# A change to a kernel

A Trainium2 kernel in raw Bass. Each change is traced through the code before it is run; then its result is given, and at the end why.

## The inputs

From the reference program:

~~~python
D_MODEL = 1024
BATCH = 1
SEQ = 256
DEPTH = 2
HEAD_DIM = 64
N_MIXERS = 2
DSW_GROUPS = ((128, 1), (512, 4), (2048, 16))
DSW_N_GROUPS = len(DSW_GROUPS)
DSW_HEADS_PER_GROUP = D_MODEL // (2 * HEAD_DIM)
DSW_HEADS = DSW_N_GROUPS * DSW_HEADS_PER_GROUP
DSW_OUT_WIDTH = DSW_HEADS_PER_GROUP * HEAD_DIM
MOBA_HEADS = D_MODEL // HEAD_DIM
MOBA_BLOCK = 256
MOBA_TOPK = 3
MOBA_Q_CHUNK = 32
D_FF = 4 * D_MODEL
REL_BUCKETS = 32
REL_MAX_DISTANCE = 2048
BIAS_HEADS = max(DSW_HEADS, MOBA_HEADS)
N_A_LAYERS = (DEPTH + 1) // 2
N_B_LAYERS = DEPTH // 2
EPS = 1e-6
NEG = -1e30
SCALE = HEAD_DIM ** -0.5
CTX_LEN = 256
GRID_W = 64
ROPE_THETA = 10000.0
QBLK = 128
A_HEADS = (D_MODEL // 2) // HEAD_DIM
A_KV_HEADS = A_HEADS // 4
A_WIDTH = A_HEADS * HEAD_DIM
B_WIDTH = D_MODEL - A_WIDTH
CONV_WIDTH = 31
AB_IN = A_WIDTH + 2 * A_KV_HEADS * HEAD_DIM + 2 * B_WIDTH
C_HEADS = (D_MODEL // 2) // HEAD_DIM
C_KV_HEADS = C_HEADS // 4
C_WIDTH = C_HEADS * HEAD_DIM
WINDOW = 128
def setup_inputs(seed=0):
    out = dict(first_inputs(seed))
    for name, value in second_inputs(seed + 1).items():
        if name != "x":
            out[name + "_2"] = value
    return out
def setup_inputs(seed=0):
    import zlib
    import numpy as np
    out = dict(_drawn_inputs(seed))
    spreads = {}
    factors = {'norm_mix': 4.647,
     'norm_ffn': 3.232,
     'a_q_gain': 8.0,
     'a_k_gain': 8.0,
     'b_q_gain': 8.0,
     'b_k_gain': 8.0,
     'ctx_2': 3.723,
     'mod_b_2': 2.802,
     'ln1_g_2': 8.0,
     'ln2_g_2': 5.759,
     'q_norm_a_2': 8.0,
     'k_norm_a_2': 8.0,
     'conv_b_2': 8.0,
     'conv_ln_g_2': 8.0,
     'conv_ln_b_2': 8.0,
     'q_norm_c_2': 8.0,
     'k_norm_c_2': 22.826,
     'sink_c_2': 8.0,
     'pool_scale_2': 8.0,
     'rt_grp_b_2': 8.0,
     'rt_exp_b_2': 8.0}
    for name, (base, spread) in spreads.items():
        noise = np.random.default_rng([zlib.crc32(name.encode()), seed]).standard_normal(out[name].shape)
        drawn = base * np.exp(spread * noise) if base else spread * noise
        out[name] = jnp.asarray(drawn.astype(out[name].dtype))
    for name, factor in factors.items():
        out[name] = (out[name] * factor).astype(out[name].dtype)
    return out
~~~

## The kernel

This version passes the check below. Parts that the changes do not touch are left out, as marked.

~~~python
from contextlib import ExitStack
import numpy as np
import concourse.bass as bass
from concourse import mybir
def Record(**fields):
    return type("Record", (), fields)
F32, I32, U32 = mybir.dt.float32, mybir.dt.int32, mybir.dt.uint32
ALU, ACT, AX = mybir.AluOpType, mybir.ActivationFunctionType, mybir.AxisListType.X
P = 128
D = 1024
KD = D // P
SEQ = CTX = 256
# ... lines 13 to 30 left out
NE = EG * EPG
CAP = 64
# ... lines 33 to 35 left out
RING = 6
TILE = 4096
def blocks_most(tokens):
    return (2 * tokens + NE * (CAP - 1)) // CAP
OVER = blocks_most(SEQ + CTX) - NE
# ... lines 41 to 50 left out
def shape_constants():
# ... lines 52 to 55 left out
    parts["slot"] = np.tile(np.arange(CAP), (P, 1))
    parts["block"] = np.tile(np.arange(NB), (P, 1))
    parts["expert"] = np.tile(np.arange(NE), (P, 1))
    parts["group"] = np.tile(np.arange(NE) // EPG, (P, 1))
    parts["over"] = np.tile(np.repeat(np.arange(OVER), NE), (P, 1))
# ... lines 61 to 90 left out
    q = np.arange(P)[:, None, None] + P * np.arange(2)[None, :, None]
    k = np.arange(SEQ + CTX)[None, None, :]
    window = np.where((abs(q - k) <= WINDOW) | (k >= SEQ), 0.0, NEG).astype(np.float32)
    band = np.zeros((SEQ, len(POOLS), SEQ), np.float32)
    for g, w in enumerate(POOLS):
        lo = np.clip(pos - w // 2, 0, SEQ)
        hi = np.clip(pos - w // 2 + w, 0, SEQ)
        inside = (pos[:, None] >= lo[None, :]) & (pos[:, None] < hi[None, :])
        band[:, g, :] = inside / (hi - lo).astype(np.float32)[None, :] - np.eye(SEQ)
    band = band.reshape(2, P, len(POOLS), SEQ).transpose(1, 0, 2, 3).reshape(P, -1)
    return table, diag, rope, window, np.ascontiguousarray(band.astype(np.float32))
VEC = {}
_row = 0
for _name, _rows in (("norm_mix", 16), ("norm_ffn", 16), ("ln1_g_2", 16), ("ln2_g_2", 16), ("conv_b_2", 4),
                     ("conv_ln_g_2", 4), ("conv_ln_b_2", 4), ("pool_scale_2", 4), ("c_2", 8), ("c_ctx_2", 8),
                     ("a_q_gain", 1), ("a_k_gain", 1), ("b_q_gain", 1), ("b_k_gain", 1),
                     ("q_norm_a_2", 1), ("k_norm_a_2", 1), ("q_norm_c_2", 1), ("k_norm_c_2", 1)):
    VEC[_name] = _row
    _row += _rows
VROWS = _row
N_VLOADS = len(VEC) + 8
ARENA = 19352
class Ring:
    def __init__(self):
        self.used, self.next = [0] * RING, 0
    def tiles(self, n, trips=1):
        slots = [(self.next + i) % RING for i in range(n)]
        per = [slots.count(s) for s in range(RING)]
        out = [Record(slot=s, first=self.used[s] + slots[:i].count(s), per=per[s])
               for i, s in enumerate(slots)]
        for s in range(RING):
# ... lines 122 to 127 stand in the diff
    def __call__(self, ins):
        ins.then_inc(self.sem, 1)
        self.n += 1
    def wait(self):
        self.eng.wait_ge(self.sem, self.n)
def build(nc, ins, out):
    ctx = ExitStack()
    with ctx:
        ctx.enter_context(nc.allow_non_contiguous_dma("column tiles of the weights, bias diagonals, vectors"))
        def sb(name, shape, dt=F32):
            return ctx.enter_context(nc.sbuf_tensor(name, shape, dt))
        def sem(name):
            return ctx.enter_context(nc.semaphore(name))
        def sems(stage, names):
            return Record(**{n: sem(f"{stage}_{n}") for n in names.split()})
        kinds, counts = {}, {}
        def shared(kind, **totals):
            if kind not in kinds:
                kinds[kind] = (sems(kind, " ".join(totals)), {n: 0 for n in totals})
            sem_set, base = kinds[kind]
            before = Record(**base)
            for n, total in totals.items():
                base[n] += total
            return sem_set, before
        def dram(name, shape):
            return nc.dram_tensor(name, shape, F32, kind="Internal").ap()
        ring = sb("ring", [P, RING, TILE])
        hx = sb("hx", [P, 2, D])
        xn = sb("xn", [P, 2, D])
        n_const = max(b for _, b in CONST.values())
        const = sb("const", [P, n_const])
# ... lines 159 to 176 left out
            assert off + n <= ARENA, (off, n)
            a = arena[:, off:off + n]
            if len(shape) == 2:
                return a.rearrange("p (a b) -> p a b", a=shape[0])
            if len(shape) == 3:
                return a.rearrange("p (a b c) -> p a b c", a=shape[0], b=shape[1])
            return a
        XT = area(0, KD, SEQ + CTX)
        XL = area(0, KD, SEQ)
        def vcol(name, i=0, n=1):
            return vec[:, VEC[name] + i:VEC[name] + i + n]
        def w8(tile, n=BANK):
            return ring[:, tile.slot, 0:KD * n].rearrange("p (k n) -> p k n", k=KD)
        def w4(tile):
            return ring[:, tile.slot, :].rearrange("p (k n) -> p k n", k=4)
        bias_a = dram("bias_a", (A_HEADS, P, SEQ))
        bias_b = dram("bias_b", (B_HEADS, P, SEQ))
        tokens_d = dram("tokens_d", (SEQ + CTX, D))
        rows_d = dram("rows_d", (SEQ + CTX, 4, D))
        mod_d = dram("mod_d", (2, 2, 6 * D))
        R = Ring()
        T_aqkv = R.tiles(9)
        T_awo = R.tiles(1)
        T_ffn = [None, None]
        T_bqkv = T_bwo = None
        for l in range(2):
            head = R.tiles(5)
            body = R.tiles(8, trips=2)
            tail = R.tiles(7)
            T_ffn[l] = Record(head=head, body=body, tail=tail)
            if l == 0:
# ... lines 208 to 216 stand in the diff
            return i * tile.per + tile.first
        def tile_full(eng, tile, i=0):
            eng.wait_ge(full[tile.slot], (use(tile, i) + 1) * 16)
        def tile_used(eng, tile, i=0):
            eng.wait_ge(used[tile.slot], use(tile, i) + 1)
        s_const, s_x = sem("const_loaded"), sem("x_loaded")
        s_set = sem("silu_zeroed_ones_set")
        s_vrows, s_vT, s_vec, s_silu = sem("vec_rows_loaded"), sem("vec_transposed"), sem("vec_ready"), sem("silu_ready")
        s_diag, s_brow, s_bsb, s_bd = sem("diag_loaded"), sem("bias_rows"), sem("bias_rows_ready"), sem("bias_stored")
        def norm_stage(src, dst, gain, shift, ready):
            s, b = shared("norm", squares=2, root=2, inverse=2, norm=2, turned=4, out=8)
            return Record(src=src, dst=dst, gain=gain, shift=shift, ready=ready, s=s, b=b,
                           turned=(s.turned, b.turned + 4), done=[(s.out, b.out + 8)],
                           read=[(s.norm, b.norm + 2), (s.squares, b.squares + 2)])
        def at(eng, *events):
            for s, v in events:
                eng.wait_ge(s, v)
        def pe_norm(pe, n):
            for t in range(2):
                pe.wait_ge(n.s.norm, n.b.norm + t + 1)
                for k in range(KD):
                    col = (k % 2) * SEQ + t * P
                    mm = pe.transpose(PS[:, k // 2, col:col + P], xn[:, t, k * P:(k + 1) * P], ident)
                    if t == 1 and k % 2:
                        mm.then_inc(n.s.turned, 1)
        def root(act, dst, total, n):
            return act.activation(dst, total, ACT.Sqrt, bias=C("eps"), scale=1.0 / n)
        def act_norm(act, n, table_ready=()):
            for s, v in n.ready:
                act.wait_ge(s, v)
            for t in range(2):
# ... lines 248 to 279 left out
        def qkv_stage(src, units, normed, squares, rotated=None):
# ... lines 281 to 284 left out
            q = Record(src=src, units=units, normed=normed, squares=squares, rotated=rotated,
                        s=s, b=b)
            products = n_qk = n_v = 0
            for u, unit in enumerate(units):
                unit.first = u == 0 or units[u - 1].tile is not unit.tile
                unit.last = u == len(units) - 1 or units[u + 1].tile is not unit.tile
                if unit.last:
                    unit.done = (used[unit.tile.slot], unit.tile.first + 1)
# ... lines 293 to 305 left out
        def unit(tile, t, width=BANK, qk=None, v=None, v_src=0):
            return Record(tile=tile, t=t, width=width, qk=qk, v=v, v_src=v_src)
        def heads(n, dst, gain=None, rope=None, dup=1):
            return Record(n=n, dst=dst, gain=gain, rope=rope, dup=dup, pairs=n * dup // 2)
        def pe_qkv(pe, q):
            waiting = None
            for u, w in enumerate(q.units):
                if w.first:
# ... lines 314 to 333 left out
        def act_qkv(act, q):
            waiting = []
            for u, w in enumerate(q.units):
# ... lines 337 to 363 left out
        def dve_qkv(dve, q):
            rotate = counts.setdefault("rotate", Count(dve, q.s.rotate))
            for u, w in enumerate(q.units):
# ... lines 367 to 401 left out
        def attention(steps, ready, biased, bufs):
# ... lines 403 to 405 left out
            a = Record(steps=steps, ready=ready, s=s, b=b, biased=biased, **bufs)
# ... lines 407 to 409 left out
        def pe_attention(pe, a):
            at(pe, *a.ready)
            for i in range(len(a.steps) + 3):
# ... lines 413 to 430 left out
                if 0 <= j < len(a.steps):
# ... lines 432 to 435 left out
                    for b, v in enumerate(vs):
# ... lines 437 to 516 left out
        def turn_stage(src, dst, tiles, width, ready):
            parts = [(t, c) for t in range(tiles) for c in range(width // BANK)]
            s, b = shared("turn", turned=len(parts), out=len(parts))
            return Record(src=src, dst=dst, parts=parts, ready=ready, s=s, b=b,
                           done=[(s.out, b.out + len(parts))])
        def pe_turn(pe, x):
            at(pe, *x.ready)
            for n, (t, c) in enumerate(x.parts):
# ... lines 525 to 530 left out
        def act_turn(act, x):
            for n, (t, c) in enumerate(x.parts):
# ... lines 533 to 535 left out
        def proj_stage(src, units, ready):
            n = len(units)
            s, b = shared("project", product=n - len({id(w.tile) for w in units}),
                          gated=n * (units[0].gate is not None), added=n)
            products = 0
            for u, w in enumerate(units):
                if u == len(units) - 1 or units[u + 1].tile is not w.tile:
                    w.done = (used[w.tile.slot], w.tile.first + 1)
# ... lines 544 to 546 left out
            return Record(src=src, units=units, s=s, b=b, ready=ready, done=[(s.added, b.added + n)])
        def pe_proj(pe, x):
            at(pe, *x.ready)
            for u, w in enumerate(x.units):
# ... lines 551 to 553 left out
                for i, (k, rhs) in enumerate(w.terms):
# ... lines 555 to 557 left out
        def dve_proj(dve, x):
            for u, w in enumerate(x.units):
                at(dve, w.done)
                src = PS[:, u % 8, :]
                if w.gate is not None:
                    dve.tensor_tensor(gated(u), src, w.gate, ALU.mult).then_inc(x.s.gated, 1)
# ... lines 564 to 568 left out
        def ffn_stage(l, tiles, ready):
# ... lines 570 to 572 left out
            return Record(l=l, t=tiles, ready=ready, s=s, b=b, done=[(s.added, b.added + 4)],
# ... lines 574 to 577 left out
        def pe_ffn(pe, f):
            s, b0 = f.s, f.b
            def w1(tile, j, i=0):
                tile_full(pe, tile, i)
                for b in range(2):
                    if not isinstance(j, int) or j:
# ... lines 584 to 589 left out
                    mm.then_inc(used[tile.slot] if b else s.w1, 1)
            def w2(tile, j, half, i=0, first=False, last=False):
                tile_full(pe, tile, i)
                pe.wait_ge(s.hidden, b0.hidden + 2 * (j + 1))
                for t in range(2):
                    for h in range(2):
                        for c in range(4):
                            mm = pe.matmul(PS[:, 4 + 2 * t + h, :], hiddenT[:, half, c, t * P:(t + 1) * P],
                                           w4(tile)[:, c, h * BANK:(h + 1) * BANK],
                                           start=first and c == 0, stop=last and c == 3)
                mm.then_inc(used[tile.slot], 1)
            def mod_sums(r, half, tiles, i):
                pe.wait_ge(s.mod_step, b0.mod_step + 2 * MOD_STEPS * (r + 1))
                for tile in tiles:
                    tile_used(pe, tile, i)
# ... lines 605 to 610 left out
            w1(T.head[0], 0)
            w1(T.head[1], 1)
            w2(T.head[4], 0, 0, first=True)
            mod_sums(0, 0, T.head[2:4], 0)
            with pe.Fori(0, 2) as i:
                for h in range(2):
                    j = 2 * i + h + 1
                    w1(T.body[4 * h], j + 1, i)
                    w2(T.body[4 * h + 3], j, 1 - h, i)
                    mod_sums(j, 1 - h, T.body[4 * h + 1:4 * h + 3], i)
            w1(T.tail[0], FF_TILES - 2)
            w2(T.tail[3], FF_TILES - 3, 1)
            mod_sums(FF_TILES - 3, 1, T.tail[1:3], 0)
            w1(T.tail[4], FF_TILES - 1)
            w2(T.tail[5], FF_TILES - 2, 0)
            w2(T.tail[6], FF_TILES - 1, 1, last=True)
        def ffn_tile(T, j):
            if j < 2:
                return T.head[j], 0
            return (T.body[4 * (j % 2)], (j - 2) // 2) if j < FF_TILES - 2 else (T.tail[4 * (j % 2)], 0)
        def mod_tiles(T, r):
            if r == 0:
                return T.head[2:4], 0
            return (T.body[4 * ((r - 1) % 2) + 1:][:2], (r - 1) // 2) if r < MOD_N // 2 - 1 else (T.tail[1:3], 0)
        def act_ffn(act, f):
            s, b0 = f.s, f.b
            for j in range(FF_TILES):
                tile, i = ffn_tile(f.t, j)
                for b in range(2):
                    if b:
                        tile_used(act, tile, i)
# ... lines 642 to 646 left out
        def dve_ffn(dve, f):
            s, b0 = f.s, f.b
            def hidden_out(j):
                for b in range(2):
                    dve.wait_ge(s.relu, b0.relu + 2 * j + b + 1)
                    dve.tensor_tensor(hiddenT[:, j % 2, 2 * b:2 * b + 2, :].rearrange("p a b -> p (a b)"),
                                      relu[:, b, :], relu[:, b, :], ALU.mult).then_inc(s.hidden, 1)
            def mod_part(r, b, tile, i, ks):
                base = b0.mod_step + (2 * r + b) * MOD_STEPS
                for k in ks:
                    for v in range(2):
# ... lines 658 to 663 left out
                        ins.then_inc(used[tile.slot] if n == MOD_STEPS else s.mod_step, 1)
# ... lines 665 to 670 left out
            for r in range(MOD_N // 2):
# ... lines 672 to 678 left out
                hidden_out(r)
# ... lines 680 to 682 left out
            hidden_out(FF_TILES - 2)
            mod_row(MOD_N // 2 - 1)
            hidden_out(FF_TILES - 1)
            tile_used(dve, f.t.tail[6])
# ... lines 687 to 718 left out
        def causal_steps(n_heads, groups, q_pair0, k_pair0, v, o, per_tile, bias_base):
            steps = []
            for h in range(n_heads):
                for t in range(2):
# ... lines 723 to 735 left out
                    steps.append(Record(scores=scores, values=values, width=groups * keys, bias=bias,
# ... lines 737 to 742 left out
        pr_a = proj_stage(ot_a, [
            Record(tile=T_awo[0], t=t, terms=[(k, w4(T_awo[0])[:, k, h * BANK:(h + 1) * BANK]) for k in range(4)],
                    res=hx[:, t, h * BANK:(h + 1) * BANK], gate=None) for t in range(2) for h in range(2)],
# ... lines 746 to 762 left out
        pr_b = proj_stage(ot_b, [
            Record(tile=T_bwo[h], t=t, terms=[(k, w8(T_bwo[h])[:, k, :]) for k in range(8)],
                    res=hx[:, t, h * BANK:(h + 1) * BANK], gate=None) for h in range(2) for t in range(2)],
# ... lines 766 to 768 left out
        def pe_moe(pe, m):
# ... lines 770 to 792 left out
                                   start=(n == 0), stop=(n == 2 * T - 1))
                mm.then_inc(s.ids, 1)
            pe.wait_ge(s.routed, b0.routed + 2)
            at(pe, (s.token_copied, T))
            extra = pe.value_load(m.regs[0:1, OVER:OVER + 1], min_val=0, max_val=m.over)
            def turn_x(u, done):
                for k in range(KD):
                    mm = pe.matmul(PS[:, 4 + u, k * CAP:(k + 1) * CAP],
                                   Xg[0:CAP, u, :].rearrange("p (m k) -> p k m", k=KD)[:, k, :],
                                   ident[0:CAP, 0:CAP], start=True, stop=True, is_transpose=k > 0)
                mm.then_inc(done, 1)
            def gate_up(u, gate, up, gate_done, up_done):
                xT = XgT[:, u, :].rearrange("p (k c) -> p k c", k=KD)
                for k in range(KD):
                    g = pe.matmul(PS[0:CAP, u, :], xT[:, k, :], w8(gate)[:, k, :], start=(k == 0), stop=(k == KD - 1))
                    if k == KD - 1:
                        g.then_inc(gate_done, 1) if gate_done is not None else None
                    h = pe.matmul(PS[CAP:P, u, :], xT[:, k, :], w8(up)[:, k, :], start=(k == 0), stop=(k == KD - 1))
                h.then_inc(up_done, 1)
            def turn_h(done):
                for k in range(4):
                    mm = pe.matmul(PS[:, 6, k * CAP:(k + 1) * CAP],
                                   hid[CAP:P, :].rearrange("p (m k) -> p k m", k=4)[:, k, :], ident[CAP:P, CAP:P],
                                   start=True, stop=True, is_transpose=k > 0)
                mm.then_inc(done, 1)
            def down(u, tile, done):
                for k in range(4):
                    for h in range(2):
                        mm = pe.matmul(PS[h * CAP:(h + 1) * CAP, 2 + u, :], hidT[:, k, :],
                                       w4(tile)[:, k, h * BANK:(h + 1) * BANK], start=(k == 0), stop=(k == 3))
                mm.then_inc(done, 1)
# ... lines 824 to 837 stand in the diff
                down(u, dn, used[dn.slot])
# ... lines 839 to 867 stand in the diff
                    pe.wait_ge(o.full, (i + 1) * 48)
                    gate_up(0, gate, up, None, o.step)
                    pe.wait_ge(o.step, i * STEPS + HIDDEN)
                    turn_h(o.step)
                    pe.wait_ge(o.step, i * STEPS + H_OUT)
                    down(0, dn, o.down)
                    pe.wait_ge(o.step, i * STEPS + Y_COPIED)
        def combine_order(T):
            return (2, 3, 0, 1)[4 - T:] if T == 4 else (0, 1)
        def act_moe(act, m):
            s, b0, T = m.s, m.b, m.tiles
            for t in range(T):
                act.wait_ge(s.token_turned, b0.token_turned + t + 1)
                if t >= 2:
                    act.wait_ge(s.token_stored[t % 2], b0.token_stored0 + 16)
                act.copy(xn[:, t % 2, :], PS[:, 2 * (t % 2):2 * (t % 2) + 2, :].rearrange("p a b -> p (a b)"))\
                   .then_inc(s.token_copied, 1)
                act.wait_ge(s.token_copied, b0.token_copied + t + 1)
                act.dma_start(tokens_d[t * P:(t + 1) * P, :], xn[:, t % 2, :]).then_inc(s.token_stored[t % 2], 16)
            act.wait_ge(s.group_top, b0.group_top + 1)
            for t in range(T):
                act.activation(m.gexp[:, t, :], m.logits[:, t, 0:EG], ACT.Exp, bias=m.ngtop[:, t:t + 1],
                               accum_out=m.gsum[:, t:t + 1]).then_inc(s.group_exp, 1)
            act.wait_ge(s.expert_gap, b0.expert_gap + 1)
            act.activation(m.ratio, m.gap, ACT.Exp).then_inc(s.expert_exp, 1)
            act.wait_ge(s.routed, b0.routed + 2)
            extra = act.value_load(m.regs[0:1, OVER:OVER + 1], min_val=0, max_val=m.over)
            act.sem_inc(s.y_copied, 2)
            def x_out(u, done):
                act.copy(XgT[:, u, :], PS[:, 4 + u, :]).then_inc(done, 1)
            def swish_gate(u, done):
# ... lines 899 to 926 stand in the diff
                    act.wait_ge(o.step, i * STEPS + X_TURNED)
                    x_out(0, o.step)
                    act.wait_ge(o.step, i * STEPS + GATE_UP)
                    swish_gate(0, o.step)
                    act.wait_ge(o.down, i + 1)
                    act.wait_ge(s.y_stored[0], b0.y_stored0 + NE // 2 * 16)
                    y_out(0, o.step)
                    act.wait_ge(o.y_stored, (i + 1) * 16)
            act.wait_ge(s.weights_ready, b0.weights_ready + 1)
            for n, t in enumerate(combine_order(T)):
                act.wait_ge(s.fetched[n], (b0.fetched0, b0.fetched2)[n // 2] + 16)
                act.activation(fetched[:, n, 0, :], fetched[:, n, 0, :], ACT.Copy, scale=m.wts[:, 0, t:t + 1])\
                   .then_inc(s.weighted, 1)
        def dve_moe(dve, m):
            s, b0, T, n = m.s, m.b, m.tiles, 2 * m.tiles
            step = counts.setdefault("routing", Count(dve, s.dve))
            def do(ins):
                step(ins)
                step.wait()
            def over(a, shape, *axes):
                for x in axes:
                    a = a.unsqueeze(x)
                return a.to_broadcast(shape)
            def flat(a):
                return a.rearrange("p a b -> p (a b)")
            dve.memset(m.prefix[:, 0, :], 0.0)
            do(dve.memset(m.g8, NEG))
            dve.wait_ge(s.logits, b0.logits + 1)
            dve.wait_ge(s.weights, b0.weights + 64)
            do(dve.tensor_tensor(m.logits, PS[:, 4, 0:T * (EG + NE)].rearrange("p (t e) -> p t e", t=T),
                                 over(m.rb, [P, T, EG + NE], 1), ALU.add))
# ... lines 958 to 964 left out
            do(dve.tensor_tensor(m.masked, over(C("group"), shape, 1), over(m.gsel, shape, 2), ALU.not_equal))
# ... lines 966 to 973 left out
            do(dve.tensor_tensor(hot, over(C("expert"), [P, n, NE], 1), over(flat(m.esel), [P, n, NE], 2),
# ... lines 975 to 1000 left out
            do(dve.tensor_tensor(tmp, hot, over(m.before, [P, n, NE], 1), ALU.mult))
            do(dve.tensor_reduce(flat(m.start), tmp, AX, ALU.add))
            pos, start, turn, spill = flat(m.pos), flat(m.start), flat(m.turn_no), flat(m.spill)
            blk, slot, esel = flat(m.blk), flat(m.slot), flat(m.esel)
# ... lines 1005 to 1012 left out
            do(dve.scalar_tensor_tensor(slot, turn, -float(CAP), pos, ALU.mult, ALU.add))
            dve.tensor_tensor(m.slot_hot, over(C("slot"), [P, n, CAP], 1), over(slot, [P, n, CAP], 2),
                              ALU.is_equal).then_inc(s.placed, 1)
            do(dve.tensor_tensor(m.blk_hot, over(C("block"), [P, n, NB], 1), over(blk, [P, n, NB], 2),
                                 ALU.is_equal))
            for j in range(2):
                part = m.blk_hot[:, j * T:(j + 1) * T, :]
                ins = dve.tensor_tensor(part, part, over(C("token")[:, 4 * j:4 * j + T], [P, T, NB], 2), ALU.mult)
                if j:
                    ins.then_inc(s.placed, 1)
            r = slice(0, 1)
            do(dve.tensor_tensor(m.full_before[r], over(through[r], [1, OVER, NE], 1),
                                 C("over")[r].rearrange("p (b e) -> p b e", b=OVER), ALU.is_le))
            do(dve.tensor_reduce(m.regsf[r, 0:OVER], m.full_before[r], AX, ALU.add))
            do(dve.tensor_scalar(m.regsf[r, 0:OVER], m.regsf[r, 0:OVER], float(NE - 1), None, ALU.min))
            do(dve.tensor_copy(m.regsf[r, OVER:OVER + 1], through[r, NE - 1:NE]))
            dve.tensor_copy(m.regs[r], m.regsf[r]).then_inc(s.routed, 1)
            def code(rows):
                do(dve.tensor_scalar(m.empty[rows], PS[rows, 7, 0:NB], 0.0, float(NOWHERE), ALU.is_equal, ALU.mult))
                do(dve.scalar_tensor_tensor(m.code[rows], PS[rows, 7, 0:NB], -1.0, m.empty[rows], ALU.add, ALU.add))
            dve.wait_ge(s.ids, b0.ids + 1)
            code(slice(0, CAP))
            dve.tensor_scalar(m.idx[0:CAP, :], m.code[0:CAP, :], 0.25, None, ALU.mult).then_inc(s.routed, 1)
            dve.wait_ge(s.routed, b0.routed + 2)
            dve.wait_ge(s.ids, b0.ids + 2)
            code(slice(CAP, P))
            dve.tensor_scalar(m.row[:, :], m.code[:, :], 2.0, C("half"), ALU.mult, ALU.add).then_inc(s.row_known, 1)
            dve.wait_ge(s.expert_exp, b0.expert_exp + 1)
            dve.wait_ge(s.group_exp, b0.group_exp + T)
            do(dve.scalar_tensor_tensor(m.den, m.ratio, 1.0, m.gsum, ALU.add, ALU.mult))
            do(dve.reciprocal(m.wts[:, 0, :], m.den))
            do(dve.tensor_tensor(m.wts[:, 1, :], m.wts[:, 0, :], m.ratio, ALU.mult))
            dve.sem_inc(s.weights_ready, 1)
            extra = dve.value_load(m.regs[0:1, OVER:OVER + 1], min_val=0, max_val=m.over)
            def hidden(u, done):
                dve.tensor_tensor(hid[CAP:P, :], PS[CAP:P, u, :], swish[CAP:P, :], ALU.mult).then_inc(done, 1)
            def h_out(done):
                dve.tensor_copy(hidT.rearrange("p a b -> p (a b)"), PS[:, 6, 0:4 * CAP]).then_inc(done, 1)
# ... lines 1051 to 1071 stand in the diff
                    dve.wait_ge(o.step, i * STEPS + SWISH)
                    dve.wait_ge(o.step, i * STEPS + GATE_UP)
                    hidden(0, o.step)
                    dve.wait_ge(o.step, i * STEPS + H_TURNED)
                    h_out(o.step)
            dve.wait_ge(second[m.l].s.gate2, second[m.l].b.gate2 + 16 * (T // 2))
            for n, t in enumerate(combine_order(T)):
                res, rows = (hx, cx)[t // 2][:, t % 2, :], fetched[:, n]
                dve.wait_ge(s.weighted, b0.weighted + n + 1)
                do(dve.scalar_tensor_tensor(rows[:, 1, :], rows[:, 1, :], m.wts[:, 1, t:t + 1], rows[:, 0, :],
                                            ALU.mult, ALU.add))
                do(dve.tensor_tensor(rows[:, 1, :], rows[:, 1, :], gates[:, t // 2, :], ALU.mult))
                dve.tensor_tensor(res, res, rows[:, 1, :], ALU.add).then_inc(s.combined, 1)
        def pool_moe(pool, m):
            s, b0, T = m.s, m.b, m.tiles
            pool.dma_start(m.rw[:, :, 0:EG], ins["rt_grp_w_2"][m.l].rearrange("(k p) e -> p k e", p=P))\
                .then_inc(s.weights, 16)
            pool.dma_start(m.rw[:, :, EG:], ins["rt_exp_w_2"][m.l].rearrange("(k p) e -> p k e", p=P))\
                .then_inc(s.weights, 16)
            pool.dma_start(m.rb[:, 0:EG], ins["rt_grp_b_2"][m.l:m.l + 1, :].to_broadcast([P, EG]))\
                .then_inc(s.weights, 16)
            pool.dma_start(m.rb[:, EG:], ins["rt_exp_b_2"][m.l:m.l + 1, :].to_broadcast([P, NE]))\
                .then_inc(s.weights, 16)
            pool.memset(Xg[0:CAP], 0.0).then_inc(s.cleared, 1)
            for u in range(2):
                pool.wait_ge(s.token_stored[u], b0.token_stored0 + 16 * (T // 2))
            pool.wait_ge(s.routed, b0.routed + 2)
            extra = pool.value_load(m.regs[0:1, OVER:OVER + 1], min_val=0, max_val=m.over)
            def gather(u, blk, done):
                pool.indirect_dma_start(out=Xg[0:CAP, u, :], out_offset=None, in_=tokens_d,
                                        in_offset=bass.IndirectOffsetOnAxis(ap=m.idx[0:CAP, blk:blk + 1], axis=0),
# ... lines 1103 to 1110 left out
            for e in range(NE + 4):
# ... lines 1112 to 1115 left out
                if e >= 4:
                    if e == 4:
                        pool.wait_ge(s.row_known, b0.row_known + 1)
                    pool.wait_ge(s.y_copied, b0.y_copied + e - 1)
                    scatter(e % 2, e - 4, s.y_stored[e % 2])
            pool.wait_ge(s.x_turned, b0.x_turned + NE)
            o = m.o
            for i in range(m.over):
                with pool.If(extra > i):
                    gather(0, NE + i, o.gathered)
                    pool.wait_ge(o.step, i * STEPS + Y_COPIED)
                    scatter(0, NE + i, o.y_stored)
                    pool.wait_ge(o.y_stored, (i + 1) * 16)
            for u in range(2):
                pool.wait_ge(s.y_stored[u], b0.y_stored0 + NE // 2 * 16)
            pool.sem_inc(s.stored, 1)
        def fetch_rows(sp, m):
            sp.wait_ge(m.s.stored, m.b.stored + 1)
            for n, t in enumerate(combine_order(m.tiles)):
                sp.dma_start(fetched[:, n, :, :], rows_d[t * P:(t + 1) * P, 0:2, :]).then_inc(m.s.fetched[n], 16)
# ... lines 1136 to 1154 left out
        second = [Record(l=l) for l in range(2)]
# ... lines 1156 to 1178 left out
        def grouped_steps(tiles, o, keys_of, bias_of, sink_of):
            steps = []
            for h in range(8):
                half, pair, kv = slice((h % 2) * HD, (h % 2) * HD + HD), h // 2, h // 4
                for t in range(tiles):
                    k0, k1 = keys_of(t)
                    steps.append(Record(
# ... lines 1186 to 1203 left out
        def out_units(T, tiles):
            return [Record(tile=T[h], t=t, terms=[(k, w8(T[h])[:, k, :]) for k in range(8)],
                            res=(hx, cx)[t // 2][:, t % 2, h * BANK:(h + 1) * BANK],
                            gate=gates[:, t // 2, h * BANK:(h + 1) * BANK])
# ... lines 1208 to 1240 left out
        def moe_stage(l, tiles, T):
            m = Record(l=l, tiles=tiles, T=T, over=blocks_most(tiles * P) - NE)
            m.blocks = NE + m.over
            T2, E = tiles // 2 * 16, NE // 2 * 16
            m.s, m.b = shared("moe", token_turned=tiles, token_copied=tiles, token_stored0=T2, token_stored1=T2,
                              weights=64, logits=1, dve=0, group_top=1, group_exp=tiles, expert_gap=1, expert_exp=1,
                              picked=1, rank=1, placed=2, ids=2, routed=2, row_known=1, cleared=1, gathered0=E, gathered1=E,
                              x_turned=NE, xT=NE, swish=NE, hidden=NE, h_turned=NE, hT=NE, y_copied=NE + 2,
                              y_stored0=E, y_stored1=E, stored=1, combined=tiles,
                              fetched0=16, fetched1=16, fetched2=8 * (tiles - 2), fetched3=8 * (tiles - 2),
                              weighted=tiles, weights_ready=1)
            m.o = sems(f"over{l}", "full down gathered step y_stored")
            m.done = [(m.s.combined, m.b.combined + tiles)]
            m.s.gathered, m.s.y_stored = (m.s.gathered0, m.s.gathered1), (m.s.y_stored0, m.s.y_stored1)
# ... lines 1255 to 1274 left out
            m.spill, m.blk, m.slot = take(2, tiles), take(2, tiles), take(2, tiles)
# ... lines 1276 to 1282 left out
        moes = [moe_stage(0, 4, T_moe[0]),
                moe_stage(1, 2, T_moe[1])]
# ... lines 1285 to 1300 left out
        def _(sp):
            def load(tile, src, i=0):
                assert tile.first or isinstance(i, int)
                if tile.first:
                    sp.wait_ge(used[tile.slot], use(tile, i))
                kk, n = src.shape[1], src.shape[2]
                sp.dma_start(ring[:, tile.slot, 0:kk * n].rearrange("p (k n) -> p k n", k=kk), src)\
                    .then_inc(full[tile.slot], 16)
            def columns(w, n, width=BANK):
                c = slice(n, n + width) if isinstance(n, int) else bass.ds(n, width)
                return w[:, c].rearrange("(k p) n -> p k n", p=P)
            def ffn_loads(l, T):
                w1, w2, mw = ins["ffn_w1"][l], ins["ffn_w2"][l], ins["mod_w_2"][l]
                def rows(j):
                    c = slice(j * BANK, (j + 1) * BANK) if isinstance(j, int) else bass.ds(j * BANK, BANK)
                    return w2[c, :].rearrange("(k p) n -> p k n", p=P)
                load(T.head[0], columns(w1, 0))
                def one_pass(tiles, r, i=0):
                    load(tiles[0], columns(w1, (r + 1) * BANK), i)
                    load(tiles[1], columns(mw, 2 * r * BANK), i)
                    load(tiles[2], columns(mw, (2 * r + 1) * BANK), i)
                    load(tiles[3], rows(r), i)
                one_pass(T.head[1:5], 0)
                with sp.Fori(0, 2) as i:
                    for h in range(2):
                        one_pass(T.body[4 * h:4 * h + 4], 2 * i + h + 1, i)
                one_pass(T.tail[0:4], MOD_N // 2 - 1)
                load(T.tail[4], columns(w1, (FF_TILES - 1) * BANK))
                load(T.tail[5], rows(FF_TILES - 2))
                load(T.tail[6], rows(FF_TILES - 1))
            sp.dma_start(hx[:, :, :], ins["x"][0].rearrange("(t p) d -> p t d", p=P)).then_inc(s_x, 16)
            sp.dma_start(const[:, :], ins["shape_table"]).then_inc(s_const, 16)
            load(T_aqkv[0], columns(ins["a_w_qkv"][0], 0))
            sp.wait_ge(s_diag, 32)
            for n in range(1, 9):
                load(T_aqkv[n], columns(ins["a_w_qkv"][0], n * BANK))
            load(T_awo[0], ins["a_w_o"][0].rearrange("(k p) n -> p k n", p=P))
            ffn_loads(0, T_ffn[0])
            for n in range(6):
                load(T_bqkv[n], columns(ins["b_w_qkv"][0], n * BANK))
            for n in range(2):
                load(T_bwo[n], columns(ins["b_w_o"][0], n * BANK))
            ffn_loads(1, T_ffn[1])
            ab, cd = ins["w_in_ab_2"][0], ins["w_in_cd_2"][0]
            load(T_ab[0], columns(ab, 0))
            load(T_ab[1], columns(ab, 512, 256))
            load(T_ab[2], columns(ab, 768))
            load(T_ab[3], columns(ab, 1280))
            for n in range(2):
                load(T_abo[n], columns(ins["w_out_ab_2"][0], n * BANK))
            def expert(w, l, e, k):
                return w[l, bass.ds(e, 1), :, :].rearrange("a (p k) n -> p (a k) n", k=k)
# ... lines 1353 to 1372 stand in the diff
            moe_loads(moes[0])
            fetch_rows(sp, moes[0])
            load(T_cd[0], columns(cd, 0))
            load(T_cd[1], columns(cd, 512, 256))
            load(T_cd[2], columns(cd, 768))
            for n in range(2):
                load(T_cdo[n], columns(ins["w_out_cd_2"][0], n * BANK))
            moe_loads(moes[1])
            fetch_rows(sp, moes[1])
        @block.tensor
        def _(pe):
            pe.wait_ge(s_const, 16)
            pe_norm(pe, n_a1)
            pe.wait_ge(s_vrows, 16 * N_VLOADS)
            pe.transpose(PS[:, 4, 0:VROWS], vrows, ident[0:VROWS, 0:VROWS]).then_inc(s_vT, 1)
            pe.wait_ge(s_diag, 32)
            pe.matmul(PS[0:A_HEADS, 5, 0:TOEP], table, diag[:, 0:TOEP], start=True, stop=True).then_inc(s_brow, 1)
            at(pe, *n_a1.done, (s_bsb, 2), (s_vec, 1))
            pe_qkv(pe, q_a)
            pe_attention(pe, at_a)
            pe_turn(pe, tn_a)
            pe_proj(pe, pr_a)
            pe_norm(pe, n_a2)
            pe.wait_ge(s_silu, 2)
            pe_ffn(pe, f_a)
            pe_norm(pe, n_b1)
            at(pe, *n_b1.done)
            pe_qkv(pe, q_b)
            pe_attention(pe, at_b)
            pe_turn(pe, tn_b)
            pe_proj(pe, pr_b)
# ... lines 1404 to 1423 left out
            for c in range(4):
                if c >= 2:
                    pe.wait_ge(s_glu.out, c - 1)
                for n, tile in enumerate(T_ab[2:4]):
# ... lines 1428 to 1432 left out
                    mm.then_inc(used[tile.slot] if c == 3 else s_glu.product, 1)
# ... lines 1434 to 1483 left out
        def _(act):
# ... lines 1485 to 1502 left out
            for j, name in enumerate(("c_2", "c_ctx_2")):
# ... lines 1504 to 1520 left out
            for c in range(4):
                at(act, (used[T_ab[3].slot], T_ab[3].first + 1) if c == 3 else (s_glu.product, 2 * c + 2))
# ... lines 1523 to 1525 left out
            at(act, (s_glu.out, 4), (s_conv.w_ready, 1), (used[T_ab[3].slot], T_ab[3].first + 1))
# ... lines 1527 to 1565 left out
        def _(dve):
# ... lines 1567 to 1624 left out
            for c in range(4):
                dve.wait_ge(s_glu.sigmoid, c + 1)
                at(dve, (used[T_ab[2].slot], T_ab[2].first + 1) if c == 3 else (s_glu.product, 2 * c + 1))
# ... lines 1628 to 1633 left out
            at(dve, (used[T_ab[3].slot], T_ab[3].first + 1))
# ... lines 1635 to 1677 left out
        def _(pool):
# ... lines 1679 to 1683 left out
            def bias_tiles(a, rows, n, heads_each, head_step, steps_each):
                for i in range(n):
# ... lines 1686 to 1689 left out
                    first = i * (1 if head_step > 1 else heads_each)
                    src = rows[first:first + head_step * (heads_each - 1) + 1:head_step].rearrange("g p k -> p g k")
# ... lines 1692 to 1698 left out
            def rope_loads(L, q_name, k_name):
                pool.dma_start(rope_src.rearrange("p a b -> p (a b)"), ins["shape_rope"]).then_inc(L.s.rope_loaded, 16)
                for v, name in enumerate((q_name, k_name)):
# ... lines 1702 to 1718 left out
            at(pool, (used[T_ab[3].slot], T_ab[3].first + 1))
# ... lines 1720 to 1757 left out
    ins = {name: nc.dram_tensor(name, a.shape, mybir.dt.from_np(a.dtype), kind="ExternalInput").ap()
           for name, a in arrays.items()}
# ... lines 1760 to 1762 left out
~~~

## The check

Each version is built for the chip and then run in the instruction-level simulator with its race detector on. The run must end, and the outputs must be finite and agree with the reference within bounds. A version can fail by a data race, a semaphore race, a deadlock, NaN or inf, wrong values, a read of memory that it has not written, or a refusal by the build. The simulator fills memory that was never written with NaN and refuses most reads of bytes that still belong to an earlier tile.

## Change 1, to the kernel above

~~~diff
--- before.py
+++ after.py
@@ -122,6 +122,8 @@
             self.used[s] += per[s] * trips
         self.next += n
         return out
+    def peek(self, n):
+        return [Record(slot=(self.next + i) % RING, times=self.used[(self.next + i) % RING]) for i in range(n)]
 class Count:
     def __init__(self, eng, sem, start=0):
         self.eng, self.sem, self.n = eng, sem, start
@@ -208,9 +210,11 @@
                 T_bqkv = R.tiles(6)
                 T_bwo = R.tiles(2)
         T_ab, T_abo = R.tiles(4), R.tiles(2)
-        T_moe = [R.tiles(6, trips=NE // 2), None]
+        def moe_tiles():
+            return Record(head=R.tiles(2), body=R.tiles(6, trips=NE // 2 - 1), tail=R.tiles(4), over=R.peek(3))
+        T_moe = [moe_tiles(), None]
         T_cd, T_cdo = R.tiles(3), R.tiles(2)
-        T_moe[1] = R.tiles(6, trips=NE // 2)
+        T_moe[1] = moe_tiles()
         full = [sem(f"tile_full{s}") for s in range(RING)]
         used = [sem(f"tile_used{s}") for s in range(RING)]
         def use(tile, i=0):
@@ -824,14 +828,13 @@
             def tokens_in(u, i):
                 pe.wait_ge(s.gathered[u], b0.gathered0 + (i + 1) * 16)
                 turn_x(u, s.x_turned)
-            def inner(e, u, i):
-                gate, up = m.T[3 * u:3 * u + 2]
+            def inner(e, u, tiles, i=0):
+                gate, up = tiles
                 pe.wait_ge(s.xT, b0.xT + e + 1)
                 tile_full(pe, gate, i)
                 tile_full(pe, up, i)
                 gate_up(u, gate, up, used[gate.slot], used[up.slot])
-            def outer(e, u, i):
-                dn = m.T[3 * u + 2]
+            def outer(e, u, dn, i=0):
                 pe.wait_ge(s.hT, b0.hT + e + 1)
                 pe.wait_ge(s.y_copied, b0.y_copied + e + 1)
                 tile_full(pe, dn, i)
@@ -839,29 +842,29 @@
             def hidden_turned(e):
                 pe.wait_ge(s.hidden, b0.hidden + e + 1)
                 turn_h(s.h_turned)
+            W = m.T
             tokens_in(0, 0)
-            inner(0, 0, 0)
+            inner(0, 0, W.head)
             tokens_in(1, 0)
             hidden_turned(0)
             with pe.Fori(0, NE // 2 - 1) as i:
                 e = 2 * i + 1
-                inner(e, 1, i)
+                inner(e, 1, W.body[0:2], i)
                 tokens_in(0, i + 1)
-                outer(e - 1, 0, i)
+                outer(e - 1, 0, W.body[2], i)
                 hidden_turned(e)
-                inner(e + 1, 0, i + 1)
+                inner(e + 1, 0, W.body[3:5], i)
                 tokens_in(1, i + 1)
-                outer(e, 1, i)
+                outer(e, 1, W.body[5], i)
                 hidden_turned(e + 1)
-            last = NE // 2 - 1
-            inner(NE - 1, 1, last)
-            outer(NE - 2, 0, last)
+            inner(NE - 1, 1, W.tail[0:2])
+            outer(NE - 2, 0, W.tail[2])
             hidden_turned(NE - 1)
-            outer(NE - 1, 1, last)
+            outer(NE - 1, 1, W.tail[3])
             o = m.o
             with pe.If(extra > 0):
                 with pe.Fori(0, extra) as i:
-                    gate, up, dn = m.T[0:3]
+                    gate, up, dn = m.T.over
                     pe.wait_ge(o.gathered, (i + 1) * 16)
                     turn_x(0, o.step)
                     pe.wait_ge(o.step, i * STEPS + X_OUT)
@@ -899,28 +902,30 @@
                 act.activation(swish[CAP:P, :], PS[0:CAP, u, :], ACT.Silu).then_inc(done, 1)
             def y_out(u, done):
                 act.copy(Yo[:, u, :], PS[:, 2 + u, :]).then_inc(done, 1)
-            def gate_out(u, i):
-                tile_used(act, m.T[3 * u], i)
+            def gate_out(u, gate, i=0):
+                tile_used(act, gate, i)
                 swish_gate(u, s.swish)
-            def rows_out(u, i):
-                tile_used(act, m.T[3 * u + 2], i)
-                if not isinstance(i, int) or i:
+            def rows_out(u, dn, i=0, first=False):
+                tile_used(act, dn, i)
+                if not first:
                     act.wait_ge(s.y_stored[u], b0.y_stored0 + i * 16)
                 y_out(u, s.y_copied)
-            gate_out(0, 0)
-            gate_out(1, 0)
-            rows_out(0, 0)
-            gate_out(0, 1)
-            rows_out(1, 0)
-            with act.Fori(1, NE // 2 - 1) as i:
-                gate_out(1, i)
-                rows_out(0, i)
-                gate_out(0, i + 1)
-                rows_out(1, i)
-            last = NE // 2 - 1
-            gate_out(1, last)
-            rows_out(0, last)
-            rows_out(1, last)
+            W, last = m.T, NE // 2 - 1
+            gate_out(0, W.head[0])
+            gate_out(1, W.body[0])
+            rows_out(0, W.body[2], first=True)
+            gate_out(0, W.body[3])
+            rows_out(1, W.body[5], first=True)
+            with act.Fori(1, last) as i:
+                gate_out(1, W.body[0], i)
+                rows_out(0, W.body[2], i)
+                gate_out(0, W.body[3], i)
+                rows_out(1, W.body[5], i)
+            gate_out(1, W.tail[0])
+            for u in range(2):
+                tile_used(act, W.tail[2 + u])
+                act.wait_ge(s.y_stored[u], b0.y_stored0 + last * 16)
+                y_out(u, s.y_copied)
             o = m.o
             with act.If(extra > 0):
                 with act.Fori(0, extra) as i:
@@ -1051,21 +1056,21 @@
             def tokens_out(e, u):
                 dve.wait_ge(s.x_turned, b0.x_turned + e + 1)
                 dve.tensor_copy(XgT[:, u, :], PS[:, 4 + u, :]).then_inc(s.xT, 1)
-            def hidden_out(e, u, i):
+            def hidden_out(e, u, up, i=0):
                 dve.wait_ge(s.swish, b0.swish + e + 1)
-                tile_used(dve, m.T[3 * u + 1], i)
+                tile_used(dve, up, i)
                 hidden(u, s.hidden)
                 dve.wait_ge(s.h_turned, b0.h_turned + e + 1)
                 h_out(s.hT)
             tokens_out(0, 0)
             tokens_out(1, 1)
-            hidden_out(0, 0, 0)
+            hidden_out(0, 0, m.T.head[1])
             with dve.Fori(0, NE // 2 - 1) as i:
                 tokens_out(2 * i + 2, 0)
-                hidden_out(2 * i + 1, 1, i)
+                hidden_out(2 * i + 1, 1, m.T.body[1], i)
                 tokens_out(2 * i + 3, 1)
-                hidden_out(2 * i + 2, 0, i + 1)
-            hidden_out(NE - 1, 1, NE // 2 - 1)
+                hidden_out(2 * i + 2, 0, m.T.body[4], i)
+            hidden_out(NE - 1, 1, m.T.tail[1])
             o = m.o
             with dve.If(extra > 0):
                 with dve.Fori(0, extra) as i:
@@ -1353,20 +1358,29 @@
             def moe_loads(m):
                 l = m.l
                 names = (("ex_gate_2", KD), ("ex_up_2", KD), ("ex_down_2", 4))
-                with sp.Fori(0, NE // 2) as i:
+                def gate_up_loads(tiles, e, i=0):
+                    for tile, (name, k) in zip(tiles, names):
+                        load(tile, expert(ins[name], l, e, k), i)
+                def down_load(tile, e, i=0):
+                    load(tile, expert(ins["ex_down_2"], l, e, 4), i)
+                gate_up_loads(m.T.head, 0)
+                with sp.Fori(0, NE // 2 - 1) as i:
                     for u in range(2):
-                        for n, (name, k) in enumerate(names):
-                            load(m.T[3 * u + n], expert(ins[name], l, 2 * i + u, k), i)
+                        gate_up_loads(m.T.body[3 * u:3 * u + 2], 2 * i + u + 1, i)
+                        down_load(m.T.body[3 * u + 2], 2 * i + u, i)
+                gate_up_loads(m.T.tail[0:2], NE - 1)
+                for u in range(2):
+                    down_load(m.T.tail[2 + u], NE - 2 + u)
                 sp.wait_ge(m.s.routed, m.b.routed + 2)
                 extra = sp.value_load(m.regs[0:1, OVER:OVER + 1], min_val=0, max_val=m.over)
-                for t in m.T[0:3]:
-                    sp.wait_ge(used[t.slot], t.first + t.per * (NE // 2))
+                for t in m.T.over:
+                    sp.wait_ge(used[t.slot], t.times)
                 for i in range(m.over):
                     with sp.If(extra > i):
                         e = sp.value_load(m.regs[0:1, i:i + 1], min_val=0, max_val=NE - 1)
                         for n, (name, k) in enumerate(names):
                             src = expert(ins[name], l, e, k)
-                            sp.dma_start(ring[:, m.T[n].slot, :].rearrange("p (k n) -> p k n", k=k), src)\
+                            sp.dma_start(ring[:, m.T.over[n].slot, :].rearrange("p (k n) -> p k n", k=k), src)\
                               .then_inc(m.o.full, 16)
                         sp.wait_ge(m.o.full, 48 * (i + 1))
                         sp.wait_ge(m.o.down, i + 1)
~~~

### Trace

1. Hunks in order.
- `Ring.peek`: reads `next` and `used`, returns records holding only `slot` and `times`.
- `moe_tiles`: the MoE's 6 tiles with NE//2 trips become head 2, body 6 with NE//2-1 trips, tail 4, plus `over`, three peeked slots.
- `pe_moe`: `inner` and `outer` take tiles explicitly; the loop indexes `W.body`; head and tail are peeled; the over loop uses `m.T.over`.
- `act_moe`: `gate_out` and `rows_out` take tiles; a `first` flag replaces the test on i; the tail is a loop over u.
- `dve_moe`: `hidden_out` takes the `up` tile.
- `moe_loads`: the load order becomes gate/up one expert ahead of down; the over loads use `over` slots and `times`.

2. Ring slots by hand. Tiles before MoE 0: 9+1, then 20, then 6+2, then 20, then 4+2, so `next` = 64 and 64 % 6 = 4. Head is slots 4,5. Body starts at 66: slots 0,1,2,3,4,5, each `per` 1. Tail starts at 72: slots 0,1,2,3. `next` = 76, so `peek(3)` gives 4,5,0. Keyword arguments are evaluated left to right, so the peek sees the counts after the tail. Does the following layout shift? Before, `next` was 70, which is 4 mod 6; now 76, also 4. T_cd keeps slots 4,5,0 and T_cdo 1,2. MoE 1 starts at 81: head 3,4, body 5,0,1,2,3,4, tail 5,0,1,2, over 3,4,5.

3. Uses per slot. Slots 4,5: head 1 plus body NE//2-1, which is NE//2. Slots 0 to 3: body NE//2-1 plus tail 1, again NE//2. These are the old totals, so `first` values of later tiles are the same. Body `first` for slot 4 is F+1, because `used` advanced for the head; for slot 0 it is F. Tail on slot 0 has F+NE//2-1. `use` returns `i * tile.per + tile.first`, so trip i of body[0] is use F+i and the tail is the next one. No number is skipped or repeated.

4. Do SP and PE agree on contents? SP: head gets gate/up 0. Trip i: body[0:2] gets gate/up of 2i+1, body[2] down of 2i, body[3:5] gate/up of 2i+2, body[5] down of 2i+1. Tail: gate/up NE-1, down NE-2, down NE-1. PE: `inner(0, 0, W.head)`. Trip 0: inner(1) on body[0:2], outer(0) on body[2], inner(2) on body[3:5], outer(1) on body[5]. Middle trip 3: inner 7, outer 6, inner 8, outer 7, against SP loads 7, 6, 8, 7. Last trip i = NE//2-2: inner NE-3, outer NE-4, inner NE-2, outer NE-3. Tail: inner NE-1, outer NE-2, outer NE-1. `zip(tiles, names)` stops after two pairs, giving gate and up with KD, and down is loaded with 4. Every expert is matched.

5. Can the ring deadlock? The load at ring position n waits on `use(tile, i)`, the consumption of position n-6. PE now consumes in ring order exactly: g, u, g, u, d, g, u, d and so on, the same as SP issues. Trip 0's body[4] (slot 4, up of 2) waits for the head gate 0, consumed by inner(0), which needs only loads already issued. Nothing PE waits for lies behind a load blocked on PE. SP waits on `routed` only after all tail loads, and PE's consumption of the tail does not need anything later on SP.

6. Could a DMA overwrite a tile still being read? `used` is incremented by the last matmul of `gate_up` for each operand, or of `down`. The TensorE page of the Trainium skill says matmuls complete in program order, so the last one's increment covers the earlier reads. Each slot's next load waits for that count, and `full` therefore has one load in flight per slot, so a wait for (use+1)*16 cannot be filled by a later load.

7. ACT. Waits in order: head[0]; body[0] i=0; body[2] i=0 `first=True`; body[3] i=0; body[5] i=0 `first=True`. Gates 0, 1, 2 and rows 0, 1. In `act.Fori(1, last)`, i=1: gate of 3 (body[0]), row 2 after `y_stored[0]` >= 16, gate 4, row 3 after `y_stored[1]` >= 16. Last trip i = last-1: gate NE-3, row NE-4, gate NE-2, row NE-3. Tail: gate NE-1, row NE-2 with `last * 16`, row NE-1 with the same. Stores on each parity before row NE-2 number NE//2-1 = last, so the wait asks precisely for all earlier scatters from that Yo half.

Did `first` drop a needed wait? It covers experts 0 and 1 only, as the old i=0 branch did. Does ACT's wait for gate e ahead of row e-1 block anything? PE issues inner(e) before outer(e-1), and inner(2) after outer(0), needing `hidden_turned(1)`, which needs swish 1, already issued. That does not stop on row 0.

8. Swish and PSUM reuse. `swish` is one buffer: could gate e overwrite it before DVE read e-1? ACT waits for gate e's matmul; PE issues inner(e) after `hidden_turned(e-1)`, whose `wait_ge(s.hidden, ...)` follows DVE's multiplication. Bank u's gate half is then also free. ACT may read partitions 0..63 while the up matmuls finish on 64..127; the PSUM page states that different quadrants of a bank may be accessed together. Banks 2+u: outer(e) waits `y_copied` e+1, with 2 seeded by `act.sem_inc(s.y_copied, 2)`, so row e-2 has been copied.

9. DVE. head[1] for 0; body[1] for 2i+1; body[4] for 2i+2; tail[1] for NE-1. body[1] and body[4] are the second members of `W.body[0:2]` and `W.body[3:5]`. `hidT` is rewritten after h_turned e, which PE issues after outer(e-1), so the down reads have completed.

10. Over path. Slots 4,5,0: `t.times` is the slot's total count, met by body[4], body[5] of the last trip and tail[0]. Reachable, since PE finishes the tail without it. PE's `gate, up, dn = m.T.over` matches the DMA order n = 0,1,2, and `w8`, `w4` need `slot` only; neither `use` nor `tile_full` receives an over record. T_cd[0] on slot 4 waits `first` = times, already met, but SP first passes `sp.wait_ge(m.o.down, i + 1)`, after the reads. For layer 1, slots 3,4,5 go the same way.

11. Build questions. `expert(..., 0, ...)` and `NE - 1` now pass a Python int to `bass.ds(e, 1)`. Could that be refused? The language description's slice helper `bass.ts(i, 128)` is shown as equal to a plain slice; the Trainium skill does not say more about `ds`. The selected shape is [1, 1024 or 512, n] either way. `assert tile.first or isinstance(i, int)` holds, as every MoE slot was used earlier. Tile sizes are 8*512 and 4*1024, both 4096. `W` and `last` are new locals; left-out lines of `pe_moe` cannot be judged for them. No semaphore or SBUF is added.

12. Weighing. No count, slot or expert disagrees, and consumption order now equals load order. The riskiest new access is the over DMA into slots 4,5,0 while the tail downs still run; `sp.wait_ge(used[t.slot], t.times)` closes it, because tail downs sit in slots 2 and 3. The residual doubt is the integer `ds` and unseen uses of `m.T`. The forecast is a pass.

Verdict before the run: it passes the check (chance of passing: 91 in 100).

### Result

The version passed the check.

## Why change 1 passed

A near version deadlocked:

~~~text
DeadlockException: Deadlock detected!
simulate(): machine quiescent with 53 timeline(s) still parked — deadlock:
  core 0 I-10310: parked on SemWait { wait: SyncWait { sync_type: semaphore, id: 233, ant_name: Some("moe_combined"), wait_mode: sem_ge_imm, wait_value: Some(4), wait_reg: None }, receive_overhead_ns: 8 }
  core 0 I-3987: parked on SemWait { wait: SyncWait { sync_type: semaphore, id: 128, ant_name: Some("norm_norm"), wait_mode: sem_ge_imm, wait_value: Some(17), wait_reg: None }, receive_overhead_ns: 29 }
~~~

From that version to this one (the hunks that bear on the fault; one other is left out):

~~~diff
--- before.py
+++ after.py
@@ -911,18 +911,18 @@
                     act.wait_ge(s.y_stored[u], b0.y_stored0 + i * 16)
                 y_out(u, s.y_copied)
-            T, last = m.T, NE // 2 - 1
-            gate_out(0, T.head[0])
-            gate_out(1, T.body[0])
-            rows_out(0, T.body[2], first=True)
-            gate_out(0, T.body[3])
-            rows_out(1, T.body[5], first=True)
+            W, last = m.T, NE // 2 - 1
+            gate_out(0, W.head[0])
+            gate_out(1, W.body[0])
+            rows_out(0, W.body[2], first=True)
+            gate_out(0, W.body[3])
+            rows_out(1, W.body[5], first=True)
             with act.Fori(1, last) as i:
-                gate_out(1, T.body[0], i)
-                rows_out(0, T.body[2], i)
-                gate_out(0, T.body[3], i)
-                rows_out(1, T.body[5], i)
-            gate_out(1, T.tail[0])
+                gate_out(1, W.body[0], i)
+                rows_out(0, W.body[2], i)
+                gate_out(0, W.body[3], i)
+                rows_out(1, W.body[5], i)
+            gate_out(1, W.tail[0])
             for u in range(2):
-                tile_used(act, T.tail[2 + u])
+                tile_used(act, W.tail[2 + u])
                 act.wait_ge(s.y_stored[u], b0.y_stored0 + last * 16)
                 y_out(u, s.y_copied)
~~~

The change most easily breaks in `act_moe`, where a name must survive: `s, b0, T = m.s, m.b, m.tiles` makes `T` the tile count, and `for n, t in enumerate(combine_order(T))` uses it again after the experts. The passing version binds the schedule with `W, last = m.T, NE // 2 - 1`, so `T` stays 4 in layer 0.

The near version wrote `T, last = m.T, NE // 2 - 1`. Python then gives `combine_order` a Record. `T == 4` is false, so it returns `(0, 1)` instead of `(2, 3, 0, 1)`. ACT therefore increments `weighted` twice, while DVE, whose `T` is still 4, waits for `b0.weighted + n + 1` up to 4.

DVE likely parks at 3, after two increments of `combined`; the message does not print that wait. It does print the consequence, `moe_combined` at 4, which is `m.done` with four tiles. The wait on `norm_norm` at 17 is likely PE in the following `pe_norm`. The rule comes from the code and from Python's name binding.

One hunk of the difference is not shown. If it is the same rename in `pe_moe`, it is not what the message needs: the printed uses of `T` there precede the line `W = m.T`. The slot and count arithmetic in the hunk shown is identical in both versions.

On a chip. No chip run of this version is shown, and a pass in the simulator leaves that open.

The trace in hindsight. The pass was reached without the decisive check. Steps 2 to 5 and 7 recount correctly and rule out the ring faults. Step 11 came nearest, but "`W` and `last` are new locals" is false for `last`: the removed lines already have `last = NE // 2 - 1`; only `W` is new. That step never asked what `T` must still mean for `combine_order(T)`, whose lines are printed for ACT.

Step 12 named the over DMA as the riskiest new access; the near run shows the name was riskier. Nor is that access new: the old `m.T[0:3]` were also slots 4, 5, 0 in layer 0 (3, 4, 5 in layer 1), waited on with the same counts. Its "tail downs sit in slots 2 and 3" holds for layer 0; layer 1's are in 1 and 2, still outside 3, 4, 5.

The result settles the integer `bass.ds` doubt for the build. Step 11 left unseen lines of `pe_moe` unjudged.

To carry over. When a change introduces a local name inside a long builder function, check every later use of that name in the function, above all counts that fix how many increments one engine gives another.
